# A change to a kernel

A Trainium2 kernel in Tile. Each change is traced through the code before it is run; then its result is given, and at the end why.

## The inputs

From the reference program:

~~~python
D_MODEL = 2048
BATCH = 1
SEQ = 256
DEPTH = 2
N_MIXERS = 4
HEADS_PER_GROUP = 4
GROUP_WIDTH = D_MODEL // N_MIXERS
HEAD_DIM = GROUP_WIDTH // HEADS_PER_GROUP
MIX_WIDTH = N_MIXERS * GROUP_WIDTH
ROPE_THETA = 10000.0
Q_BLOCK = 128
RET_CHUNK = 128
HGRN_CHUNK = 64
NSA_CMP_LEN = 32
NSA_CMP_STRIDE = 16
NSA_SLC_LEN = 64
NSA_TOPK = 16
NSA_WINDOW = 512
N_MEM = 256
XATTN_HEADS = 4
XATTN_DIM = 128
D_FF = 5632
CONV_WIDTH = 3
NORM_EPS = 1e-6
MASK_VALUE = -1e30
FORCED_SCORE = 1e4
MIN_FORGET = 1e-6
IN_COLS = 12 * GROUP_WIDTH + 6 * HEAD_DIM + 3 * HEADS_PER_GROUP
kernel_name = 'hybrid_parallel_head_groups_decoder'
_drawn_inputs = setup_inputs
def setup_inputs(seed: int = 0) -> dict:
    key = jax.random.key(seed)
    k = jax.random.split(key, 26)
    f32 = jnp.float32
    def normal(kk, shape, scale):
        return jax.random.normal(kk, shape, f32) * scale
    def gain(kk, shape):
        return 1.0 + 0.02 * jax.random.normal(kk, shape, f32)
    L = DEPTH
    XW = XATTN_HEADS * XATTN_DIM
    offset = jax.random.randint(k[2], (BATCH, 1), 0, 1024, dtype=jnp.int32)
    return {
        'x': normal(k[0], (BATCH, SEQ, D_MODEL), 1.0),
        'mem': normal(k[1], (BATCH, N_MEM, D_MODEL), 1.0),
        'positions': offset + jnp.arange(SEQ, dtype=jnp.int32)[None, :],
        'mix_norm': gain(k[3], (L, D_MODEL)),
        'w_in': normal(k[4], (L, D_MODEL, IN_COLS), D_MODEL ** -0.5),
        'ret_norm': gain(k[5], (L, GROUP_WIDTH)),
        'hgrn_lb_logits': normal(k[6], (L, GROUP_WIDTH), 0.5),
        'hgrn_norm': gain(k[7], (L, GROUP_WIDTH)),
        'nsa_pos_k': normal(k[8], (L, NSA_CMP_LEN, HEAD_DIM), 0.1),
        'nsa_pos_v': normal(k[9], (L, NSA_CMP_LEN, HEAD_DIM), 0.1),
        'nsa_w_ck': normal(k[10], (L, NSA_CMP_LEN, HEAD_DIM, HEAD_DIM), (NSA_CMP_LEN * HEAD_DIM) ** -0.5),
        'nsa_w_cv': normal(k[11], (L, NSA_CMP_LEN, HEAD_DIM, HEAD_DIM), (NSA_CMP_LEN * HEAD_DIM) ** -0.5),
        'w_out': normal(k[12], (L, MIX_WIDTH, D_MODEL), MIX_WIDTH ** -0.5),
        'xattn_norm': gain(k[13], (L, D_MODEL)),
        'mem_norm': gain(k[14], (L, D_MODEL)),
        'xattn_wq': normal(k[15], (L, D_MODEL, XW), D_MODEL ** -0.5),
        'xattn_wk': normal(k[16], (L, D_MODEL, XW), D_MODEL ** -0.5),
        'xattn_wv': normal(k[17], (L, D_MODEL, XW), D_MODEL ** -0.5),
        'xattn_wo': normal(k[18], (L, XW, D_MODEL), XW ** -0.5),
        'ffn_norm': gain(k[19], (L, D_MODEL)),
        'ffn_w_up': normal(k[20], (L, D_MODEL, 2 * D_FF), D_MODEL ** -0.5),
        'ffn_conv_w': normal(k[21], (L, CONV_WIDTH, 2 * D_FF), CONV_WIDTH ** -0.5),
        'ffn_conv_b': normal(k[22], (L, 2 * D_FF), 0.01),
        'ffn_w_down': normal(k[23], (L, D_FF, D_MODEL), D_FF ** -0.5),
        'final_norm': gain(k[24], (D_MODEL,)),
    }
def setup_inputs(seed=0):
    import zlib
    import numpy as np
    out = dict(_drawn_inputs(seed))
    spreads = {}
    factors = {'ret_norm': 6.309,
     'hgrn_norm': 6.772,
     'nsa_pos_k': 8.0,
     'xattn_norm': 8.0,
     'mem_norm': 8.0,
     'ffn_norm': 2.743,
     'ffn_conv_b': 5.695,
     'final_norm': 2.84}
    for name, (base, spread) in spreads.items():
        noise = np.random.default_rng([zlib.crc32(name.encode()), seed]).standard_normal(out[name].shape)
        drawn = base * np.exp(spread * noise) if base else spread * noise
        out[name] = jnp.asarray(drawn.astype(out[name].dtype))
    for name, factor in factors.items():
        out[name] = (out[name] * factor).astype(out[name].dtype)
    return out
~~~

## The kernel

This version passes the check below. Parts that the changes do not touch are left out, as marked.

~~~python
import math
from contextlib import ExitStack
import numpy as np
import concourse.bass as bass
import concourse.tile as tile
from concourse import mybir
F32 = mybir.dt.float32
F32R = mybir.dt.float32r
I32 = mybir.dt.int32
U8 = mybir.dt.uint8
AF = mybir.ActivationFunctionType
OP = mybir.AluOpType
AX = mybir.AxisListType
L = 2
S = 256
D = 2048
H = 4
KT = D // 128
FF = 5632
FT = FF // 128
EPS = 1e-6
SCALE = 128 ** -0.5
NEG = -1e30
ROUND = 1.5 * 2.0 ** 23
SEG = {}
# ... lines 26 to 31 left out
IN_GROUPS = (("gq", "B", ("gq",)), ("gf", "A", ("gf",)), ("gi", "A", ("gi",)),
# ... lines 33 to 36 left out
ROUNDS = (8, 8, 8, 6, 6, 8)
CHUNK = [(c * 512, c * 512 + 512) for c in range(4)]
def plan():
    units = []
    def add(name, l, ks, segs):
        units.append((name, l, tuple(ks), tuple(segs)))
    def add_b(name, l, o, first):
        for p, j in PAIR if first else APART:
            add(name, l, range(4 * j, 4 * j + 4), [(o + 256 * p, o + 256 * p + 256)])
    def add_up(l, g, j):
        add("ffn_w_up", l, range(4 * j, 4 * j + 4), [(o + g * 128, o + g * 128 + 128) for o in (0, FF)])
    for l in range(L):
        for _, kind, segs in IN_GROUPS:
# ... lines 50 to 81 left out
def ffn_order():
    order, g0 = [], 0
    down = []
    for n in ROUNDS:
        order += [("up", g, None) for g in (g0, g0 + 1)] if g0 else [("first", 0, None)]
        order += down
        order += [("up", g, None) for g in range(g0 + 2, g0 + n)]
        gs = list(range(g0 // 2, (g0 + n) // 2))
        down = [("down", gs, c) for c in range(4)]
        g0 += n
    order += [("down0", gs[:-1], 0), ("down0", gs[:-1], 1), ("down1", gs[-1:], 0), ("down1", gs[-1:], 1)]
    return order + down[2:]
APART = tuple((p, j) for p in range(2) for j in range(4))
PAIR = ((0, 0), (1, 0), (0, 1), (1, 1), (0, 2), (0, 3), (1, 2), (1, 3))
WO_ORDER = ((0, 0), (1, 0), (0, 1), (1, 1), (2, 0), (2, 1), (3, 0), (3, 1))
OUT_PAIRS = (4, 5, 6, 7, 2, 3, 0, 1)
def pairs(js):
    return [(2 * j, 2 * j + 1) for j in js]
def width(u):
    return len(u[2]) * sum(b - a for a, b in u[3])
PC = {}
_o = 0
for _n, _w in (("mix", 16), ("xattn", 16), ("mem", 16), ("ffn", 16), ("ret", 4), ("hgrn", 4),
               ("cw", 3 * 2 * FT), ("cb", 2 * FT), ("pk", 32), ("pv", 32)):
    PC[_n] = _o
    _o += _w
NPC = _o
def shape_consts():
    f = np.float32
    i = np.arange(128)
    c = {}
    lg = np.log1p(-np.exp2(-5.0 - np.arange(H)))
    rel = (i[None, :] - i[:, None]).astype(np.float64)
    dec = np.zeros((128, H, 2, 128))
    for h in range(H):
        dec[:, h, 0] = np.where(rel >= 0, np.exp(lg[h] * np.maximum(rel, 0)), 0.0)
        dec[:, h, 1] = np.exp(lg[h] * (rel + 128))
    ident = np.eye(128)
    ones = np.ones((128, 128))
    tri = (i[:, None] >= i[None, :]) * 1.0
    T = np.zeros((128, 8, 128))
    M = np.zeros((128, 5, 128), np.float32)
    for n in range(128):
# ... lines 125 to 129 left out
        M[n // 8 * 8:n, 0, n] = 1
        for e, b in enumerate((8, 16, 32, 64)):
            mid = n // (2 * b) * 2 * b + b
            for j in ((1 + e,) if b < 64 else (4, 6)):
# ... lines 134 to 136 left out
                    T[n + 1:mid, j, n] = 1
            if n >= mid:
                M[mid - b:mid, 1 + e, n] = 1
        T[n + 1:, 5, n] = 1
        T[:n + 1, 7, n] = 1
    sbm = np.where(i[:, None] < i[None, :], 0.0, NEG)
    cm = np.concatenate([np.zeros((128, 128)), np.where(i[None, :] > i[:, None], NEG, 0.0)], axis=1)
    last = np.arange(15) * 16 + 31
    ok = np.stack([last[None, :] <= (t * 128 + i)[:, None] for t in range(2)], axis=1)
    inv = (10000.0 ** (-(np.arange(64) / 64))).astype(f)
    half_pi = np.full((128, 1), np.pi / 2)
    parts = [("ident", ident), ("ones", ones), ("inv", np.broadcast_to(inv, (128, 64))), ("hpi", half_pi),
             ("tri", tri), ("dec", dec * SCALE), ("sbm", sbm), ("cm", cm),
             ("sel", (i[:, None] % 32 == np.arange(15)[None, :]) * 1.0), ("cadd", np.where(ok, 0.0, NEG)), ("cmul", ok * 1.0)]
    off, cols = {}, 0
    for n, a in parts:
        w = a.reshape(128, -1).shape[1]
        off[n] = (cols, w)
        cols += w
    big = np.concatenate([a.reshape(128, -1).astype(f) for _, a in parts], axis=1)
    return off, np.ascontiguousarray(big), np.concatenate([T, M], axis=1).astype(f)
TWO_PI = 2 * np.pi
def _center(v):
    r = math.fmod(v, TWO_PI)
    return r - TWO_PI if r > math.pi else r
def _split9(v):
    a = round(v * 512) / 512
    return a, v - a
C1 = _split9(_center(2.0 ** 22))
C0 = _split9(_center(2.0 ** 12))
TP = _split9(TWO_PI)
class Unit:
    __slots__ = ("off", "cols", "nk", "pe", "end", "ks", "raw", "hi", "lo", "at")
def body(ctx, tc, w, x, xt_in, mem, mem_t, pos, consts, masks, pars, lbl, wck, wcv, fnorm, out):
    nc = tc.nc
    AHEAD, HI, LO = 6, 3, 2
    off, _, _ = shape_consts()
    units_w = iter(plan())
    cursor = [0]
    sb = ctx.enter_context(tc.tile_pool(name="sb", bufs=1))
    pp = ctx.enter_context(tc.tile_pool(name="pp", bufs=4, space=bass.MemoryType.PSUM))
    ctx.enter_context(tc.manual_schedule())
    V, A, P, T = nc.vector, nc.scalar, nc.gpsimd, nc.tensor
    count = [0]
    def nm(p):
        count[0] += 1
        return f"{p}{count[0]}"
    def s_tile(shape):
        return sb.tile(shape, F32, name=nm("s"), tag="s", bufs=NS)
    def small(n):
        return sb.tile([128, n], F32, name=nm("m"), tag="m", bufs=32, padded_shape=[128, 16])
    def wk(shape):
        return pp.tile(shape, F32, name=nm("wk"), tag="wk", bufs=4)
    def acc(shape):
        return pp.tile(shape, F32, name=nm("acc"), tag="acc", bufs=4)
    def xt_tile(tag):
        return sb.tile([128, 2, 256], F32R, name=nm(tag), tag=tag, bufs=16)
    def f(ap):
        return ap.bitcast(F32)
    table = [None]
    TABLES = {AF.Exp: "natural_log_exp_and_others", AF.Ln: "natural_log_exp_and_others", AF.Silu: "silu_and_others",
              AF.Sin: "silu_and_others", AF.Sigmoid: "sigmoid_and_others"}
    def load_table(func):
        want = TABLES.get(func, table[0])
        if want != table[0]:
            A.preload_act_table_set(want)
            table[0] = want
    def act(o, i, func, scale=1.0, bias=0.0, accum=None):
        load_table(func)
        if accum is None:
            A.activation(o, i, func, bias=bias, scale=scale)
        else:
            A.activation(o, i, func, bias=bias, scale=scale, accum_out=accum)
    def tt(o, a, b, op):
        V.tensor_tensor(o, a, b, op=op)
    def stt(o, a, s, b, op0, op1):
        V.scalar_tensor_tensor(o, a, s, b, op0=op0, op1=op1)
    def ts(o, a, s1, s2, op0, op1=None):
        if op1 is None:
            V.tensor_scalar(o, a, s1, None, op0=op0)
        else:
            V.tensor_scalar(o, a, s1, s2, op0=op0, op1=op1)
    def hi_part(dst, ps, g=None):
        if g is None:
            A.copy(dst[:, 0, :], ps)
        else:
            act(dst[:, 0, :], ps, AF.Copy, scale=g)
    def lo_part(dst, ps, g=None):
        if g is None:
            tt(dst[:, 1, :], ps, f(dst[:, 0, :]), OP.subtract)
        else:
            stt(dst[:, 1, :], ps, g, f(dst[:, 0, :]), OP.mult, OP.subtract)
    held = [0]
    def bank(shape):
        while held[0] >= 4:
            yield
        held[0] += 1
        return wk(shape)
    def drop():
        held[0] -= 1
    def bc(ap, n):
        return ap[:, None, :].to_broadcast([128, n, ap.shape[-1]])
    ncst = sum(v[1] for v in off.values())
    cst = sb.tile([128, ncst], F32, name="cst", tag="cst")
    msk = sb.tile([128, 5, 128], U8, name="msk", tag="msk")
    seg = sb.tile([128, 1024], F32R, name="seg", tag="seg")
    cmps = sb.tile([128, 2, 128], F32, name="cmps", tag="cmps")
    P.memset(cmps, 0.0)
    def c(n, a=0, b=None):
        o, wd = off[n]
        return cst[:, o + a:o + (wd if b is None else b)]
    ident = c("ident")
    xs = [[sb.tile([128, 512], F32, name=f"x{t}{k}", tag=f"x{t}{k}") for k in range(4)] for t in range(2)]
    par = [sb.tile([128, NPC], F32, name=f"par{l}", tag="par", bufs=2) for l in range(L)]
    posi = sb.tile([128, 2], I32, name="posi", tag="posi")
    early = off["tri"][0]
    nc.sync.dma_start(par[0][:, 0:16], pars[0, :, 0:16])
    def turned(src, k, q):
        r = []
        for p in range(2):
            o = s_tile([128, 2, 256])
            q.dma_start(o, src[2 * k + p].rearrange("p (a b) -> p a b", a=2))
            r.append(o)
        return r
    def more(i):
        if i in (1, 3, 5, 7):
            k = i // 2
            for t in range(2):
                nc.sync.dma_start(xs[t][k], x[t * 128:(t + 1) * 128, k * 512:(k + 1) * 512])
        elif i == 6:
            nc.sync.dma_start(cst[:, 0:early], consts[:, 0:early])
            nc.sync.dma_start(posi, pos.rearrange("b (t p) -> p (b t)", p=128))
        elif i in (14, 16, 18, 20):
            g = (i - 14) // 2
            n = 4 if g < 3 else 1
            stage[g] = s_tile([128, n, 128])
            nc.sync.dma_start(stage[g], masks[:, 4 * g:4 * g + n])
        elif i in (19, 21, 23, 25):
            g = (i - 19) // 2
            j = stage.pop(g)
            if g < 2:
                A.copy(seg[:, 512 * g:512 * g + 512], j.rearrange("p a b -> p (a b)"))
            else:
                n = j.shape[1]
                P.tensor_copy(msk[:, 4 * g - 8:4 * g - 8 + n], j)
        elif i == 26:
            nc.sync.dma_start(par[0][:, 16:], pars[0, :, 16:])
        elif i == 32:
            nc.sync.dma_start(cst[:, early:], consts[:, early:])
        elif i == 100:
            nc.sync.dma_start(par[1], pars[1])
    stage = {}
    def pc(l, n, i):
        o = PC[n] + i
        return par[l][:, o:o + 1]
    tabs = sb.tile([128, 2, 2, 64], F32, name="tabs", tag="tabs")
    rtab = sb.tile([128, 2, 2, 64], F32, name="rtab", tag="rtab")
    front, lanes = [], [[], [], []]
    def start(gen):
        front.append(gen)
    def advance(gen):
        try:
            next(gen)
            return True
        except StopIteration:
            return False
    def staggered(gens, gap):
        live, n = [], 0
        gens = list(gens)
        while live or gens:
            if gens and n % gap == 0:
                live.append(gens.pop(0))
            live[:] = [g for g in live if advance(g)]
            n += 1
            yield
    def tick():
        front[:] = [g for g in front if advance(g)]
        for lane in lanes:
            if lane and not advance(lane[0]):
                lane.pop(0)
    units = []
    def unit(pe, end, ks):
        u = Unit()
        spec = next(units_w)
        u.off, u.nk = cursor[0], len(spec[2])
        u.cols = sum(b - a for a, b in spec[3])
        u.pe, u.end, u.ks = pe, end, ks
        u.raw = u.hi = u.lo = None
        cursor[0] += 128 * u.nk * u.cols
        units.append(u)
    def u_dma(u):
        n = u.nk * u.cols
        u.raw = sb.tile([128, n], F32, name=nm("raw"), tag="raw", bufs=AHEAD - LO + 1, padded_shape=[128, 1024])
        nc.sync.dma_start(u.raw, bass.AP(tensor=w.tensor, offset=u.off, ap=[[n, 128], [1, n]]))
    def u_hi(u):
        n = u.nk * u.cols
        u.hi = sb.tile([128, n], F32R, name=nm("hi"), tag="hi", bufs=HI + 1, padded_shape=[128, 1024])
        A.copy(u.hi, u.raw)
    def u_lo(u):
        n = u.nk * u.cols
        u.lo = sb.tile([128, n], F32R, name=nm("lo"), tag="lo", bufs=LO + 1, padded_shape=[128, 1024])
        tt(u.lo, u.raw, f(u.hi), OP.subtract)
        u.raw = None
    def mm_a(u, ps, xk, kk, n, first, last, rows=(0, 1)):
        hi = u.hi[:, kk * n:(kk + 1) * n]
        lo = u.lo[:, kk * n:(kk + 1) * n]
        for t in rows:
            xh = xk[:, 0, t * 128:(t + 1) * 128]
            xl = xk[:, 1, t * 128:(t + 1) * 128]
            T.matmul(ps[t][:, 0:n], lhsT=xh, rhs=hi, start=first, stop=False)
            T.matmul(ps[t][:, 0:n], lhsT=xh, rhs=lo, start=False, stop=False)
            T.matmul(ps[t][:, 0:n], lhsT=xl, rhs=hi, start=False, stop=last)
    def group_a(src, klists, n, end, st=None, first=True, last=True):
        st = {} if st is None else st
        z = len(klists) - 1
        for i, kl in enumerate(klists):
            def pe(u, i=i, kl=kl):
                if first and i == 0:
                    st["ps"] = [acc([128, 512]) for _ in range(2)]
                for j, k in enumerate(kl):
                    mm_a(u, st["ps"], src(k), j, n, first and i == 0 and j == 0,
                         last and i == z and j == len(kl) - 1)
            def done():
                start(end(st.pop("ps")))
            unit(pe, done if last and i == z else None, lambda kl=kl: tuple(src(k) for k in kl))
        return st
    def group_tail(src, klists, n, ends):
        st = {}
        z = len(klists) - 1
        late = []
        def products(u, kl, i, rows):
            for j, k in enumerate(kl):
                mm_a(u, st["ps"], src(k), j, n, i == 0 and j == 0, i == z and j == len(kl) - 1, rows)
        for i, kl in enumerate(klists):
            def pe(u, i=i, kl=kl):
                if i == 0:
                    st["ps"] = [acc([128, 512]) for _ in range(2)]
                if i < z - LO:
                    products(u, kl, i, (0, 1))
                elif i == z - LO:
                    late.extend((units[u.at + d], klists[i + d], i + d) for d in range(LO + 1))
                    late[:] = [(v, v.hi, v.lo, a, b) for v, a, b in late]
                    for v, _, _, a, b in late:
                        products(v, a, b, (0,))
                else:
                    for v, hi, lo, a, b in late:
                        v.hi, v.lo = hi, lo
                        products(v, a, b, (1,))
                    del late[:]
            def done(i=i):
                start(ends[i == z](st["ps"][i == z]))
            unit(pe, done if i in (z - LO, z) else None,
                 lambda i=i: tuple(src(k) for kl in (klists if i >= z - LO else klists[:i + 1]) for k in kl))
            units[-1].at = len(units) - 1
    def group_b(src, ends, order):
        sts = [{} for _ in ends]
        for g, i in order:
            def pe(u, i=i, st=sts[g]):
                if i == 0:
                    st["ps"] = [acc([128, 2, 256]) for _ in range(2)]
                for kk in range(4):
                    xk = src(4 * i + kk)
                    a, z = i == 0 and kk == 0, i == 3 and kk == 3
                    for q in range(2):
                        o = st["ps"][q]
                        at = kk * 256 + q * 128
                        T.matmul(o.rearrange("p a b -> p (a b)"), lhsT=u.hi[:, at:at + 128],
                                 rhs=xk.rearrange("p a b -> p (a b)"), start=a, stop=False)
                        T.matmul(o[:, 1, :], lhsT=u.lo[:, at:at + 128], rhs=xk[:, 0, :], start=False, stop=z)
            def done(st=sts[g], end=ends[g]):
                start(end(st.pop("ps")))
            unit(pe, done if i == 3 else None, lambda i=i: tuple(src(4 * i + kk) for kk in range(4)))
    def whole(ps):
        o = s_tile([128, 2, 256])
        for q in range(2):
            A.copy(o[:, q, :], ps[q][:, 1, :])
        yield
        for q in range(2):
            tt(o[:, q, :], ps[q][:, 0, :], o[:, q, :], OP.add)
        return o
    def rsqrt(ms, n, scale):
        m, y, z = small(n), small(n), small(n)
        ts(m, ms, scale, EPS, OP.mult, OP.add)
        yield
        act(y, m, AF.Ln)
        act(y, y, AF.Exp, scale=-0.5)
        yield
        tt(z, y, y, OP.mult)
        tt(z, z, m, OP.mult)
        ts(z, z, -0.5, 1.5, OP.mult, OP.add)
        tt(y, y, z, OP.mult)
        return y
    class Norm:
        def __init__(self, src, l, name, tag):
            self.src, self.l, self.name, self.tag = src, l, name, tag
            self.k = [None] * KT
            self.ss = None
            self.r = self.rb = None
        def squares(self, k, rows=(0, 1)):
            if self.ss is None:
                self.ss = sb.tile([128, 2, 4], F32, name=nm("ss"), tag="ss", bufs=2)
            for t in rows:
                act(s_tile([128, 512]), self.src(t, k), AF.Square, accum=self.ss[:, t, k:k + 1])
        def chunk(self, k):
            ps = []
            for p in range(2):
                o = yield from bank([128, 2, 256])
                for q in range(2):
                    for t in range(2):
                        T.transpose(o[:, q, t * 128:(t + 1) * 128],
                                    self.src(t, k)[:, (2 * p + q) * 128:(2 * p + q + 1) * 128], ident)
                    ps.append((o[:, q, :], 4 * k + 2 * p + q, xt_tile(self.tag)))
            yield
            for o, i, x_ in ps:
                hi_part(x_, o, pc(self.l, self.name, i))
            yield
            for o, i, x_ in ps:
                lo_part(x_, o, pc(self.l, self.name, i))
                self.k[i] = x_
            drop()
            drop()
        def chunk_of(self, k, tiles):
            ps = [(tiles[i // 2][:, i % 2, :], 4 * k + i, xt_tile(self.tag)) for i in range(4)]
            for o, i, x_ in ps:
                hi_part(x_, o, pc(self.l, self.name, i))
            yield
            for o, i, x_ in ps:
                lo_part(x_, o, pc(self.l, self.name, i))
                self.k[i] = x_
        def finish(self, rows=True, keep=None):
            tot = small(2)
            V.tensor_reduce(tot, self.ss, axis=AX.X, op=OP.add)
            y = yield from rsqrt(tot, 2, 1.0 / D)
            tag = keep or "r"
            r = sb.tile([128, 2], F32, name=nm("r"), tag=tag, bufs=1 if keep else 2)
            V.tensor_copy(r, y)
            if rows:
                dg = s_tile([128, 2, 128])
                for t in range(2):
                    ts(dg[:, t, :], ident, r[:, t:t + 1], None, OP.mult)
                yield
                ps = yield from bank([128, 256])
                T.matmul(ps, lhsT=c("ones"), rhs=dg.rearrange("p a b -> p (a b)"), start=True, stop=True)
                yield
                self.rb = sb.tile([128, 256], F32, name=nm("rb"), tag=tag + "b", bufs=1 if keep else 2)
                A.copy(self.rb, ps)
                drop()
            self.r = r
    def known(norm):
        while norm.r is None:
            yield
    def tables():
        pf = small(2)
        V.tensor_copy(pf, posi)
        n64 = lambda: s_tile([128, 2, 64])
        def rnd(o, a, s):
            ts(o, a, s, ROUND, OP.mult, OP.add)
            ts(o, o, -ROUND, None, OP.add)
        ang, n, lo = n64(), n64(), n64()
# ... lines 496 to 503 left out
        hi = n
# ... lines 505 to 529 left out
    def rope(ps, dst, t, nh):
        p = ps.rearrange("p (h x) -> p h x", h=nh)
        d = dst.rearrange("p (h x) -> p h x", h=nh)
        cs = bc(rtab[:, t, 0, :], nh)
        sn = bc(rtab[:, t, 1, :], nh)
        j = s_tile([128, nh, 128])
        tt(d[:, :, 0:64], p[:, :, 0:64], cs, OP.mult)
        tt(d[:, :, 64:128], p[:, :, 64:128], cs, OP.mult)
        tt(j[:, :, 0:64], p[:, :, 64:128], sn, OP.mult)
        tt(j[:, :, 64:128], p[:, :, 0:64], sn, OP.mult)
        tt(d[:, :, 0:64], d[:, :, 0:64], j[:, :, 0:64], OP.subtract)
        tt(d[:, :, 64:128], d[:, :, 64:128], j[:, :, 64:128], OP.add)
    def layer(l):
        W = {}
        nrm = W["nrm"] = NORM[l]
        src = lambda k: nrm.k[k]
        mix = [None] * 16
        W["mix"] = mix
        def need(*names):
            while any(n not in W for n in names):
                yield
        def rt(t):
            return nrm.r[:, t:t + 1]
        def ev_rb(name, scale=None):
            def ev(ps):
                o = yield from whole(ps)
                yield from known(nrm)
                if scale is None:
                    tt(o, o, bc(nrm.rb, 2), OP.mult)
                else:
                    stt(o, o, scale, bc(nrm.rb, 2), OP.mult, OP.mult)
                part = W.pop(name + "0", None)
                if part is None:
                    W[name + "0"] = o
                else:
                    W[name] = [part, o]
            return ev
        def ev_act(name, func):
            def ev(ps):
                yield from known(nrm)
                r = []
                for t in range(2):
                    o = s_tile([128, 512])
                    act(o, ps[t], func, scale=rt(t))
                    r.append(o)
                W[name] = r
            return ev
        def ev_gates(ps):
            yield from ()
            r = []
            for t in range(2):
                o = s_tile([128, 512])
                act(o, ps[t], AF.Silu, scale=rt(t))
                r.append(o)
            W["rg"], W["gg"] = r, W.pop("gx")
            for t in range(2):
                act(W["gg"][t], W["gg"][t], AF.Silu)
        def ev_rope(name):
            def ev(ps):
                yield from known(nrm)
                r = []
                for t in range(2):
                    o = s_tile([128, 512])
                    rope(ps[t], o, t, 4)
                    r.append(o)
                    yield
                W[name] = r
            return ev
# ... lines 598 to 617 left out
        def ev_k2(ps):
            yield from known(nrm)
            nv = s_tile([128, 2, 2, 128])
            for t in range(2):
                act(nv[:, t, 0, :], ps[t][:, 0:128], AF.Copy, scale=rt(t))
                act(nv[:, t, 1, :], ps[t][:, 256:384], AF.Copy, scale=rt(t))
                rope(ps[t][:, 128:256], W["nk"][t][:, 384:512], t, 1)
                yield
            W["nv"] = nv
        def to_feat(src_t, heads):
            ps = yield from bank([128, len(heads), 256])
            for q, h in enumerate(heads):
                for t in range(2):
                    T.transpose(ps[:, q, t * 128:(t + 1) * 128], src_t[t][:, h * 128:(h + 1) * 128], ident)
            yield
            o = s_tile([128, len(heads), 256])
            A.copy(o, ps)
            drop()
            return o
        def to_mix(y, heads, base, gname):
# ... lines 638 to 649 left out
            drop()
        def cols(h):
            return slice(h * 128, (h + 1) * 128)
        def hgrn():
# ... lines 654 to 698 left out
            for t in range(2):
                parts = [sb.tile([128, 512], F32R, name=nm("lg"), tag="s", bufs=NS) for _ in range(2)]
# ... lines 701 to 715 left out
            for p in range(2):
# ... lines 717 to 719 left out
                de = sb.tile([128, 4, 4, 128], F32, name=nm("de"), tag="de", bufs=1)
                db = sb.tile([128, 2, 4, 128], F32, name=nm("db"), tag="db", bufs=1)
# ... lines 722 to 869 left out
        def nsa():
# ... lines 871 to 883 left out
            def wload(i, g):
                t_ = s_tile([128, 4, 128])
                P.dma_start(t_, (wck, wcv)[i][l, 4 * g:4 * g + 4].rearrange("l d e -> d l e"))
                ws[i, g] = t_
# ... lines 888 to 901 left out
            kc = sb.tile([128, 15], F32, name=nm("kc"), tag="kc", bufs=1)
            vc = sb.tile([128, 128], F32, name=nm("vc"), tag="vc", bufs=1)
# ... lines 904 to 1024 left out
        def ret():
# ... lines 1026 to 1037 left out
            def score(h):
                qh, kh = qT[h // 2][:, h % 2, :], kT[h // 2][:, h % 2, :]
                ps = yield from bank([128, 384])
                T.matmul(ps[:, 0:256], lhsT=kh[:, 0:128], rhs=qh, start=True, stop=True)
                T.matmul(ps[:, 256:384], lhsT=kh[:, 128:256], rhs=qh[:, 128:256], start=True, stop=True)
                yield
                o = s_tile([128, 384])
                tt(o[:, 0:256], ps[:, 0:256], c("dec", 256 * h, 256 * h + 256), OP.mult)
                tt(o[:, 256:384], ps[:, 256:384], c("dec", 256 * h, 256 * h + 128), OP.mult)
                drop()
                st.append(o)
# ... lines 1049 to 1052 left out
            def out_pair(p):
# ... lines 1054 to 1060 left out
                stat = sb.tile([128, 4, 6], F32, name=nm("bs"), tag="bs", bufs=2)
                mv = sb.tile([128, 4, 2], F32, name=nm("mv"), tag="mv", bufs=2)
# ... lines 1063 to 1081 left out
        def sticks():
            yield from staggered([stick(h) for h in range(H)], 3)
        def begin():
            lanes[0].append(hgrn())
            lanes[1].append(nsa())
            lanes[2].append(sticks())
            lanes[2].append(ret())
# ... lines 1089 to 1101 left out
        def pe_first(u):
            begin()
            pe0(u)
        units[at0].pe = pe_first
        nx = Norm(lambda t, k: xs[t][k], l, "xattn", "xt")
        def add_chunk(k, norm, rows, after=None):
            def ev(ps):
                for t in range(2):
                    tt(xs[t][k], xs[t][k], ps[t], OP.add)
                yield
                start(norm.chunk(k))
                norm.squares(k)
                if k == 3:
                    yield
                    yield from norm.finish(rows)
                    if after:
                        after()
# ... lines 1119 to 1125 left out
        X = {}
        mtiles, mtok = {}, {}
        nm_ = Norm(lambda t, k: mtok[t, k], l, "mem", "mg")
        def memory():
            for k in range(2):
                mtiles[k] = turned(mem_t, k, P)
            yield
            for k in range(4):
                yield from nm_.chunk_of(k, mtiles.pop(k))
                if k < 2:
                    mtiles[k + 2] = turned(mem_t, k + 2, P)
# ... lines 1137 to 1151 left out
        def mem_known():
            while "r" not in MEM:
                yield
        X["q"], X["k"] = [], []
        def ev_xq(ps):
            o = yield from whole(ps)
            X["q"].append(o)
        def ev_xk(ps):
            o = yield from whole(ps)
            yield from mem_known()
            tt(o, o, bc(MEM["rb"], 2), OP.mult)
            X["k"].append(o)
            if len(X["k"]) == 2:
                yield
                X["p"] = {}
                rs = small(2)
                ts(rs, nx.r, SCALE, None, OP.mult)
                lanes[0].append(staggered([xsoft(h, rs) for h in range(H)], 1))
        X["v"] = {}
        def ev_xv(v):
            def ev(ps):
                yield from mem_known()
                o = s_tile([128, 2, 256])
                for t in range(2):
                    act(o[:, t, :], ps[t][:, 0:256], AF.Copy, scale=MEM["r"][:, t:t + 1])
                X["v"][v] = o
                for q in range(2):
                    start(xout(2 * v + q))
            return ev
# ... lines 1181 to 1211 left out
        def xout(h):
# ... lines 1213 to 1222 left out
            yield
            lo_part(o, po)
            drop()
            xo[h] = o
        at1 = len(units)
        group_b(lambda k: nx.k[k], [ev_xq] * 2, PAIR)
        group_b(lambda k: nm_.k[k], [ev_xk] * 2, APART)
# ... lines 1230 to 1232 left out
        if l == 0:
            hook(at1 - 14, lambda: start(mem_factor()))
        nf = Norm(lambda t, k: xs[t][k], l, "ffn", "xt")
        xsrc = lambda q: xo[q]
        wo = {}
        for k, j in WO_ORDER:
            wo[k] = group_a(xsrc, pairs([j]), 512, add_chunk(k, nf, True), st=wo.get(k), first=j == 0, last=j == 1)
        gts = {}
        def ev_up(g):
            def ev(ps):
                u = yield from whole(ps)
                yield from known(nf)
                tt(u, u, bc(nf.rb, 2), OP.mult)
                yield
                o = s_tile([128, 2, 256])
                for q in range(2):
                    ft = q * FT + g
                    act(o[:, q, :], u[:, q, :], AF.Identity, scale=pc(l, "cw", 4 * FT + ft), bias=pc(l, "cb", ft))
                yield
                for q in range(2):
                    ft = q * FT + g
                    stt(o[:, q, 1:256], u[:, q, 0:255], pc(l, "cw", 2 * FT + ft), o[:, q, 1:256], OP.mult, OP.add)
                    stt(o[:, q, 2:256], u[:, q, 0:254], pc(l, "cw", ft), o[:, q, 2:256], OP.mult, OP.add)
                yield
                act(o[:, 0, :], o[:, 0, :], AF.Silu)
                yield
                tt(o[:, 0, :], o[:, 0, :], o[:, 1, :], OP.mult)
                yield
                x_ = xt_tile("mg")
                hi_part(x_, o[:, 0, :])
                yield
                lo_part(x_, o[:, 0, :])
                gts[g] = x_
            return ev
        def ev_part(k):
            def ev(ps):
                yield from ()
                for t in range(2):
                    tt(xs[t][k], xs[t][k], ps[t], OP.add)
            return ev
        nn = None
        if l + 1 < L:
            nn = NORM[l + 1] = Norm(lambda t, k: xs[t][k], l + 1, "mix", "xt")
        def ev_last(k):
            return last_chunk(k) if nn is None else add_chunk(k, nn, True, lambda: scale_tables(nn))
        gsrc = lambda q: gts.get(q)
        tail = [FT // 2 - 1]
        part = {}
        for what, g, k in ffn_order():
            if what == "first":
                group_b(lambda q: nf.k[q], [ev_up(0), ev_up(1)], PAIR)
            elif what == "up":
                group_b(lambda q: nf.k[q], [ev_up(g)], APART[:4])
            elif what == "down" and g[-1] == tail[-1] and k == 3 and nn is None:
                group_tail(gsrc, pairs(g), 512, (last_rows(0), last_rows(1)))
            elif what == "down":
                group_a(gsrc, pairs(g), 512, ev_last(k) if g[-1] == tail[-1] else ev_part(k))
            elif what == "down0":
                part[k] = group_a(gsrc, pairs(g), 512, None, last=False)
            else:
                group_a(gsrc, pairs(g), 512, ev_last(k), st=part[k], first=False)
    fin = {}
    def last_chunk(k):
        def ev(ps):
            if k == 2:
                load_table(AF.Exp)
            if k == 0:
                fin["g"] = []
                for j in range(4):
                    g = s_tile([128, 512])
                    P.dma_start(g, bass.AP(tensor=fnorm.tensor, offset=j * 512, ap=[[0, 128], [1, 512]]))
                    fin["g"].append(g)
                fin["n"] = Norm(lambda t, q: xs[t][q], 0, None, None)
            n = fin["n"]
            for t in range(2):
                tt(xs[t][k], xs[t][k], ps[t], OP.add)
            yield
            n.squares(k)
            for t in range(2):
                tt(xs[t][k], xs[t][k], fin["g"][k], OP.mult)
        return ev
    def last_rows(t):
        def ev(ps):
            n = fin["n"]
            tt(xs[t][3], xs[t][3], ps, OP.add)
            n.squares(3, (t,))
            tot = small(1)
            V.tensor_reduce(tot, n.ss[:, t], axis=AX.X, op=OP.add)
            steps = rsqrt(tot, 1, 1.0 / D)
            while True:
                try:
                    next(steps)
                except StopIteration as e:
                    r = e.value
                    break
            for q in range(4):
                if q % 2 == 0:
                    act(xs[t][q], xs[t][q], AF.Copy, scale=r[:, 0:1])
                elif q == 1:
                    ts(xs[t][q], xs[t][q], r[:, 0:1], None, OP.mult)
                else:
                    stt(xs[t][q], xs[t][q], r[:, 0:1], fin["g"][q], OP.mult, OP.mult)
                nc.sync.dma_start(out[t * 128:(t + 1) * 128, q * 512:(q + 1) * 512], xs[t][q])
            yield from ()
        return ev
    def scale_tables(norm):
        for t in range(2):
            ts(rtab[:, t], tabs[:, t], norm.r[:, t:t + 1], None, OP.mult)
    hooks = {}
    def hook(i, fn):
        hooks.setdefault(i, []).append(fn)
    NORM, MEM, xT = {}, {}, {}
    def first_norm():
        n = NORM[0]
        for k in range(4):
            yield from n.chunk_of(k, xT.pop(k))
        for k in range(4):
            yield
            n.squares(k)
            yield
        yield from n.finish(True)
        yield from tables()
        scale_tables(n)
    NORM[0] = Norm(lambda t, k: xs[t][k], 0, "mix", "xt")
    for l in range(L):
        layer(l)
    n = len(units)
    for i in range(AHEAD):
        if i < 4:
            xT[i] = turned(xt_in, i, nc.sync)
        u_dma(units[i])
    load_table(AF.Exp)
    first = first_norm()
    next(first)
    u_hi(units[0])
    u_hi(units[1])
    next(first)
    start(first)
    u_hi(units[2])
    for i in range(LO):
        u_lo(units[i])
    for i in range(n):
        if i + AHEAD < n:
            u_dma(units[i + AHEAD])
        more(i)
        if i + HI < n:
            u_hi(units[i + HI])
        if i + LO < n:
            u_lo(units[i + LO])
        u = units[i]
        for _ in range(100):
            if None not in u.ks():
                break
            tick()
        u.pe(u)
        u.hi = u.lo = None
        tick()
        if u.end:
            u.end()
        for fn in hooks.get(i, ()):
            fn()
    for _ in range(400):
        if not front and not any(lanes):
            break
        tick()
NS = 20
def kernel(**inputs):
    import concourse.bacc as bacc
    from concourse.bass_utils import run_bass_kernel_spmd
    nc, arrays, _ = build(inputs)
    r = run_bass_kernel_spmd(nc, [arrays], core_ids=[0])
    return r.results[0]["out_0_dram"]
def host_arrays(inputs):
    inp = {k: np.asarray(v) for k, v in inputs.items()}
    units = plan()
    total = sum(128 * width(u) for u in units)
    w = np.empty(total, np.float32)
    o = 0
    for name, l, ks, segs in units:
        src = inp[name][l]
        n = sum(b - a for a, b in segs)
        size = 128 * len(ks) * n
        dst = w[o:o + size].reshape(128, len(ks), n)
        for i, k in enumerate(ks):
            at = 0
            for a, b in segs:
                dst[:, i, at:at + b - a] = src[k * 128:(k + 1) * 128, a:b]
                at += b - a
        o += size
    def cols(a):
        return a.reshape(L, -1, 128).transpose(0, 2, 1)
    pars = np.concatenate(
        [cols(inp["mix_norm"]), cols(inp["xattn_norm"]), cols(inp["mem_norm"]), cols(inp["ffn_norm"]),
         cols(inp["ret_norm"]), cols(inp["hgrn_norm"]), cols(inp["ffn_conv_w"]), cols(inp["ffn_conv_b"]),
         cols(inp["nsa_pos_k"]), cols(inp["nsa_pos_v"])], axis=2)
    _, big, masks = shape_consts()
    def turned(a):
        return a.T.reshape(8, 2, 128, S).transpose(0, 2, 1, 3).reshape(8, 128, 2 * S)
    return {"w": w, "x": inp["x"][0], "xt": turned(inp["x"][0]), "mem": inp["mem"][0], "memt": turned(inp["mem"][0]), "positions": inp["positions"], "consts": big,
            "masks": masks, "pars": pars, "hgrn_lb_logits": inp["hgrn_lb_logits"], "nsa_w_ck": inp["nsa_w_ck"],
            "nsa_w_cv": inp["nsa_w_cv"], "final_norm": inp["final_norm"]}
def build(inputs, bodyfn=body):
    import concourse.bacc as bacc
    nc = bacc.Bacc("TRN2", target_bir_lowering=False, num_devices=1)
    arrays, args = {}, []
    for name, a in host_arrays(inputs).items():
        a = np.ascontiguousarray(a)
        arrays[f"in_{name}_dram"] = a
        args.append(nc.dram_tensor(f"in_{name}_dram", a.shape, mybir.dt.from_np(a.dtype), kind="ExternalInput").ap())
    out = nc.dram_tensor("out_0_dram", (1, S, D), mybir.dt.from_np(np.dtype("float32")), kind="ExternalOutput").ap()
    with tile.TileContext(nc) as tc, ExitStack() as ctx:
        bodyfn(ctx, tc, *args, out.rearrange("b s d -> (b s) d"))
    return nc, arrays, out
~~~

## The check

Each version is built for the chip and then run in the instruction-level simulator with its race detector on. The run must end, and the outputs must be finite and agree with the reference within bounds. A version can fail by a data race, a semaphore race, a deadlock, NaN or inf, wrong values, a read of memory that it has not written, or a refusal by the build. The simulator fills memory that was never written with NaN and refuses most reads of bytes that still belong to an earlier tile. Tile gives a tile its slot at its first write; tiles of one tag take their slots in the order in which the code first writes them, while other ready work may be reordered; a deadlock over slots is found when the kernel is built.

## Change 1, to the kernel above

~~~diff
--- before.py
+++ after.py
@@ -146,6 +146,7 @@
     inv = (10000.0 ** (-(np.arange(64) / 64))).astype(f)
     half_pi = np.full((128, 1), np.pi / 2)
     parts = [("ident", ident), ("ones", ones), ("inv", np.broadcast_to(inv, (128, 64))), ("hpi", half_pi),
+             ("eps", np.full((128, 1), EPS)),
              ("tri", tri), ("dec", dec * SCALE), ("sbm", sbm), ("cm", cm),
              ("sel", (i[:, None] % 32 == np.arange(15)[None, :]) * 1.0), ("cadd", np.where(ok, 0.0, NEG)), ("cmul", ok * 1.0)]
     off, cols = {}, 0
@@ -250,7 +251,7 @@
     par = [sb.tile([128, NPC], F32, name=f"par{l}", tag="par", bufs=2) for l in range(L)]
     posi = sb.tile([128, 2], I32, name="posi", tag="posi")
     early = off["tri"][0]
-    nc.sync.dma_start(par[0][:, 0:16], pars[0, :, 0:16])
+    nc.scalar.dma_start(par[0][:, 0:16], pars[0, :, 0:16])
     def turned(src, k, q):
         r = []
         for p in range(2):
@@ -324,18 +325,24 @@
         u.raw = u.hi = u.lo = None
         cursor[0] += 128 * u.nk * u.cols
         units.append(u)
+    def parts_of(u):
+        n = u.nk * u.cols
+        return ((0, n // 2), (n // 2, n)) if u.off == 0 else ((0, n),)
     def u_dma(u):
         n = u.nk * u.cols
         u.raw = sb.tile([128, n], F32, name=nm("raw"), tag="raw", bufs=AHEAD - LO + 1, padded_shape=[128, 1024])
-        nc.sync.dma_start(u.raw, bass.AP(tensor=w.tensor, offset=u.off, ap=[[n, 128], [1, n]]))
+        for a, b in parts_of(u):
+            nc.sync.dma_start(u.raw[:, a:b], bass.AP(tensor=w.tensor, offset=u.off + a, ap=[[n, 128], [1, b - a]]))
     def u_hi(u):
         n = u.nk * u.cols
         u.hi = sb.tile([128, n], F32R, name=nm("hi"), tag="hi", bufs=HI + 1, padded_shape=[128, 1024])
-        A.copy(u.hi, u.raw)
+        for a, b in parts_of(u):
+            A.copy(u.hi[:, a:b], u.raw[:, a:b])
     def u_lo(u):
         n = u.nk * u.cols
         u.lo = sb.tile([128, n], F32R, name=nm("lo"), tag="lo", bufs=LO + 1, padded_shape=[128, 1024])
-        tt(u.lo, u.raw, f(u.hi), OP.subtract)
+        for a, b in parts_of(u):
+            tt(u.lo[:, a:b], u.raw[:, a:b], f(u.hi[:, a:b]), OP.subtract)
         u.raw = None
     def mm_a(u, ps, xk, kk, n, first, last, rows=(0, 1)):
         hi = u.hi[:, kk * n:(kk + 1) * n]
@@ -360,32 +367,39 @@
                 start(end(st.pop("ps")))
             unit(pe, done if last and i == z else None, lambda kl=kl: tuple(src(k) for k in kl))
         return st
-    def group_tail(src, klists, n, ends):
+    def group_tail(src, klists, n, end, half):
         st = {}
         z = len(klists) - 1
         late = []
-        def products(u, kl, i, rows):
+        w = n // 2
+        def products(hi, lo, kl, i, p):
             for j, k in enumerate(kl):
-                mm_a(u, st["ps"], src(k), j, n, i == 0 and j == 0, i == z and j == len(kl) - 1, rows)
+                xk = src(k)
+                a, b = i == 0 and j == 0, i == z and j == len(kl) - 1
+                t, c0, c1 = ((0, 0, n), (1, 0, w), (1, w, n))[p]
+                xh, xl = (xk[:, q, t * 128:(t + 1) * 128] for q in range(2))
+                o = st["ps"][p][:, 0:c1 - c0]
+                T.matmul(o, lhsT=xh, rhs=hi[:, j * n + c0:j * n + c1], start=a, stop=False)
+                T.matmul(o, lhsT=xh, rhs=lo[:, j * n + c0:j * n + c1], start=False, stop=False)
+                T.matmul(o, lhsT=xl, rhs=hi[:, j * n + c0:j * n + c1], start=False, stop=b)
         for i, kl in enumerate(klists):
             def pe(u, i=i, kl=kl):
                 if i == 0:
-                    st["ps"] = [acc([128, 512]) for _ in range(2)]
+                    st["ps"] = [acc([128, 512]), acc([128, 512]), wk([128, 512])]
                 if i < z - LO:
-                    products(u, kl, i, (0, 1))
+                    for p in range(3):
+                        products(u.hi, u.lo, kl, i, p)
                 elif i == z - LO:
-                    late.extend((units[u.at + d], klists[i + d], i + d) for d in range(LO + 1))
-                    late[:] = [(v, v.hi, v.lo, a, b) for v, a, b in late]
-                    for v, _, _, a, b in late:
-                        products(v, a, b, (0,))
-                else:
-                    for v, hi, lo, a, b in late:
-                        v.hi, v.lo = hi, lo
-                        products(v, a, b, (1,))
+                    late.extend((units[u.at + d].hi, units[u.at + d].lo, klists[i + d], i + d) for d in range(LO + 1))
+                    for p in range(2):
+                        for v in late:
+                            products(*v, p)
+                        end(0, None, st["ps"][0]) if p == 0 else half(st["ps"][1])
+                    for v in late:
+                        products(*v, 2)
+                    end(1, half, st["ps"][2])
                     del late[:]
-            def done(i=i):
-                start(ends[i == z](st["ps"][i == z]))
-            unit(pe, done if i in (z - LO, z) else None,
+            unit(pe, None,
                  lambda i=i: tuple(src(k) for kl in (klists if i >= z - LO else klists[:i + 1]) for k in kl))
             units[-1].at = len(units) - 1
     def group_b(src, ends, order):
@@ -414,17 +428,20 @@
         for q in range(2):
             tt(o[:, q, :], ps[q][:, 0, :], o[:, q, :], OP.add)
         return o
-    def rsqrt(ms, n, scale):
+    def rsqrt(ms, n, scale, more=None):
         m, y, z = small(n), small(n), small(n)
-        ts(m, ms, scale, EPS, OP.mult, OP.add)
+        more = c("eps") if more is None else more
+        act(y, ms, AF.Ln, scale=scale, bias=more)
+        ts(m, ms, scale, more, OP.mult, OP.add)
+        act(y, y, AF.Exp, scale=-0.5)
+        ts(m, m, -0.5, None, OP.mult)
         yield
-        act(y, m, AF.Ln)
-        act(y, y, AF.Exp, scale=-0.5)
-        yield
-        tt(z, y, y, OP.mult)
-        tt(z, z, m, OP.mult)
-        ts(z, z, -0.5, 1.5, OP.mult, OP.add)
-        tt(y, y, z, OP.mult)
+        if n == 1:
+            stt(z, y, m, y, OP.mult, OP.mult)
+        else:
+            tt(z, y, y, OP.mult)
+            tt(z, z, m, OP.mult)
+        stt(y, z, 1.5, y, OP.add, OP.mult)
         return y
     class Norm:
         def __init__(self, src, l, name, tag):
@@ -1284,7 +1301,7 @@
             elif what == "up":
                 group_b(lambda q: nf.k[q], [ev_up(g)], APART[:4])
             elif what == "down" and g[-1] == tail[-1] and k == 3 and nn is None:
-                group_tail(gsrc, pairs(g), 512, (last_rows(0), last_rows(1)))
+                group_tail(gsrc, pairs(g), 512, last_rows, last_half)
             elif what == "down":
                 group_a(gsrc, pairs(g), 512, ev_last(k) if g[-1] == tail[-1] else ev_part(k))
             elif what == "down0":
@@ -1311,30 +1328,39 @@
             for t in range(2):
                 tt(xs[t][k], xs[t][k], fin["g"][k], OP.mult)
         return ev
-    def last_rows(t):
-        def ev(ps):
-            n = fin["n"]
-            tt(xs[t][3], xs[t][3], ps, OP.add)
-            n.squares(3, (t,))
-            tot = small(1)
-            V.tensor_reduce(tot, n.ss[:, t], axis=AX.X, op=OP.add)
-            steps = rsqrt(tot, 1, 1.0 / D)
-            while True:
-                try:
-                    next(steps)
-                except StopIteration as e:
-                    r = e.value
-                    break
-            for q in range(4):
-                if q % 2 == 0:
-                    act(xs[t][q], xs[t][q], AF.Copy, scale=r[:, 0:1])
-                elif q == 1:
-                    ts(xs[t][q], xs[t][q], r[:, 0:1], None, OP.mult)
-                else:
-                    stt(xs[t][q], xs[t][q], r[:, 0:1], fin["g"][q], OP.mult, OP.mult)
-                nc.sync.dma_start(out[t * 128:(t + 1) * 128, q * 512:(q + 1) * 512], xs[t][q])
-            yield from ()
-        return ev
+    def last_half(ps):
+        x1, n = xs[1][3], fin["n"]
+        tt(x1[:, 0:256], x1[:, 0:256], ps[:, 0:256], OP.add)
+        act(s_tile([128, 256]), x1[:, 0:256], AF.Square, accum=n.ss[:, 1, 3:4])
+        so_far(1, 4)
+        tt(x1[:, 0:256], x1[:, 0:256], fin["g"][3][:, 0:256], OP.mult)
+    def so_far(t, k):
+        fin[t] = small(1)
+        V.tensor_reduce(fin[t], fin["n"].ss[:, t, 0:k], axis=AX.X, op=OP.add)
+        ts(fin[t], fin[t], 1.0 / D, EPS, OP.mult, OP.add)
+    def last_rows(t, half, ps):
+        at = 0 if half is None else 256
+        x3 = xs[t][3]
+        if half is None:
+            so_far(t, 3)
+        tt(x3[:, at:512], x3[:, at:512], ps[:, 0:512 - at], OP.add)
+        tot = small(1)
+        act(s_tile([128, 512 - at]), x3[:, at:512], AF.Square, accum=tot)
+        tt(x3[:, at:512], x3[:, at:512], fin["g"][3][:, at:512], OP.mult)
+        steps = rsqrt(tot, 1, 1.0 / D, fin[t])
+        while True:
+            try:
+                next(steps)
+            except StopIteration as e:
+                r = e.value
+                break
+        for q in (1, 0, 2, 3):
+            if q == 0:
+                act(xs[t][q], xs[t][q], AF.Copy, scale=r[:, 0:1])
+            else:
+                ts(xs[t][q], xs[t][q], r[:, 0:1], None, OP.mult)
+            (nc.scalar if q in (0, 3) else nc.sync).dma_start(out[t * 128:(t + 1) * 128, q * 512:(q + 1) * 512],
+                                                               xs[t][q])
     def scale_tables(norm):
         for t in range(2):
             ts(rtab[:, t], tabs[:, t], norm.r[:, t:t + 1], None, OP.mult)
@@ -1344,7 +1370,7 @@
     NORM, MEM, xT = {}, {}, {}
     def first_norm():
         n = NORM[0]
-        for k in range(4):
+        for k in range(1, 4):
             yield from n.chunk_of(k, xT.pop(k))
         for k in range(4):
             yield
@@ -1357,20 +1383,34 @@
     for l in range(L):
         layer(l)
     n = len(units)
-    for i in range(AHEAD):
-        if i < 4:
-            xT[i] = turned(xt_in, i, nc.sync)
-        u_dma(units[i])
+    xT[0] = turned(xt_in, 0, nc.scalar)
+    u_dma(units[0])
+    u_dma(units[1])
+    for i in range(1, 4):
+        xT[i] = turned(xt_in, i, nc.sync)
+        u_dma(units[i + 1])
+    u_dma(units[5])
     load_table(AF.Exp)
     first = first_norm()
-    next(first)
-    u_hi(units[0])
+    first_parts = parts_of(units[0])
+    u = units[0]
+    u.hi = sb.tile([128, 1024], F32R, name=nm("hi"), tag="hi", bufs=HI + 1)
+    u.lo = sb.tile([128, 1024], F32R, name=nm("lo"), tag="lo", bufs=LO + 1)
+    tiles = xT.pop(0)
+    for h, (a, b) in enumerate(first_parts):
+        xk = [xt_tile("xt") for _ in range(2)]
+        for i in range(2):
+            hi_part(xk[i], tiles[h][:, i, :], pc(0, "mix", 2 * h + i))
+        for i in range(2):
+            lo_part(xk[i], tiles[h][:, i, :], pc(0, "mix", 2 * h + i))
+            NORM[0].k[2 * h + i] = xk[i]
+        A.copy(u.hi[:, a:b], u.raw[:, a:b])
+        tt(u.lo[:, a:b], u.raw[:, a:b], f(u.hi[:, a:b]), OP.subtract)
+    u.raw = None
     u_hi(units[1])
-    next(first)
+    u_lo(units[1])
     start(first)
     u_hi(units[2])
-    for i in range(LO):
-        u_lo(units[i])
     for i in range(n):
         if i + AHEAD < n:
             u_dma(units[i + AHEAD])
~~~

### Trace

1. Hunks in order.
 - `shape_consts`: a one-column part "eps" is added before "tri". `cst` grows by 4 bytes per partition and `early` by one column.
 - `par[0][:, 0:16]` moves to the scalar queue.
 - `parts_of`, `u_dma`, `u_hi`, `u_lo`: the unit with `off == 0` is handled in two column halves (tags raw, hi, lo).
 - `group_tail`: three accumulators (two `acc`, one `wk`). The end work is called inside `pe` and no longer passes through `start`.
 - `rsqrt`: Ln takes its bias from an AP, there is one yield instead of two, and the algebra is folded.
 - `last_half`, `so_far`, `last_rows`: row tile 1 is finished in halves, with running sums in `fin[t]`.
 - `first_norm` starts at k=1, and the startup builds chunk 0 and unit 0 by hand.

2. "eps": who writes it before its first read? `more(6)` loads `cst[:, 0:early]`, and eps lies before "tri". In `first_norm`, ticks 1 to 4 do chunks 1 to 3, `squares(0..3)` come on ticks 5, 7, 9 and 11, and `finish` on tick 12. Each trip gives one tick, plus at most one extra if unit 1 wants chunk 1. Tick 12 then falls at trip 10 or 11, after `more(6)`. The squares read `xs[t][k]` at trip 3 or 4, then 5 or 6, 7 or 8, and 9 or 10. Their loads are at trips 1, 3, 5 and 7, so every one precedes its reader.

3. Startup, unit 0. If it is four k-tiles of 256 columns, n is 1024 and the parts are 0..512 and 512..1024. The list that fixes unit 0 is partly left out, but the `[128, 1024]` hi and lo tiles and the kk*256 addressing fit that size. The DRAM side starts at `u.off + a` with row step n, so both halves land in place. `tiles[h][:, i, :]` is k = 2h+i, matching `turned`. `NORM[0].k[0..3]` are set before unit 0's `ks`.

4. Can the startup queues block? Six raw tiles share five slots, so the DMA of unit 5 waits for the release of `units[0].raw`. That release needs `A.copy` and the subtract, which need unit 0's own two DMAs, xT[0] and par. The first are ahead on the sync queue; the other two are on the scalar queue. Nothing behind unit 5's DMA is needed, so there is no cycle. The hi slots (4) and lo slots (3) get the same 3 and 2 tiles before the loop as before.

5. `rsqrt` arithmetic. y = (scale·ms+more)^-0.5 and m = -0.5·(scale·ms+more). For n=1, `stt(z, y, m, y)` gives m·y², and the last stt gives (m·y²+1.5)·y: one Newton step, as before. For n>1 the two `tt` form the same product. The bias and second scalar are `[128,1]` SBUF fp32 operands, which the Trainium skill's ScalarE and VectorE pages both allow. Inner `more` shadows the function only locally.

6. `group_tail` size. The last round has 8 groups, so `gs` has 4 entries, klists has 4, z=3 and z-LO=1. Trip 0 runs products for p=0,1,2. Trip 1 gathers units at+0, +1 and +2; `u_lo(units[i + LO])` was emitted in that same trip before `pe`, so hi and lo exist. Trips 2 and 3 do nothing. Start is set at i=0, j=0 and stop at i=3, last j, per accumulator. Each accumulator is its own bank, so `first_mm` in one clears no bits of another. PSUM: two acc for chunk 3 beside two for chunk 2 fill the four slots, and one of four wk is used.

7. Who writes the columns that `so_far` reads? `last_rows(0, None, ...)` calls `so_far(0, 3)`, which reads `ss[:, 0, 0:3]`. Column 2 is written only by `n.squares(k)` in `last_chunk(2)`, which comes after that generator's `yield`. The order of units ends with `down[2:]`, that is chunk 2 and then chunk 3 at once.

8. Running the main loop by hand. Let m be the trip of chunk 2's last unit. The loop does `u.pe(u)`, then `tick()`, then `u.end()`.
 - Trip m: the end starts the chunk 2 generator, with nothing of it run yet.
 - Trip m+1 (tail i=0): pe does products. The tick runs the generator to its `yield`: `load_table` and the two adds into `xs[t][2]`.
 - Trip m+2 (tail i=1 = z-LO): `pe` comes before the trip's tick. Inside it `end(0, None, ...)` emits `so_far(0, 3)`.
 `squares(2)` is emitted only by the tick after that `pe`.

9. Could an extra tick close the gap? The loop ticks early only if `None` is in `u.ks()`. For tail i=1, `ks` returns gts of the last four pairs. The down1 units and chunk 2's four units already needed those same gts entries through `gsrc`, and `gts` is never emptied. So `ks` breaks at once and no tick is inserted. The removed `done` had deferred this work through `start`, so it ran after the tick that emits `squares(2)`.

10. What the read finds. The final norm's `ss` is a fresh tile of tag "ss", whose columns 0 and 1 are written by `squares(0)` and `squares(1)`. No instruction emitted before the reduce writes column 2. Tile derives its edges from accesses already traced, so the later write is only ordered after the read. The tag has `bufs=2` and several Norms have used it, so column 2 holds bytes of an earlier tile. The simulator refuses that. `so_far(1, 4)` does the same for row tile 1.

11. The same ordering harms `xs[t][2]` too: it is scaled and sent out before `fin["g"][2]` is multiplied in. That would be wrong values, but it comes after the reduce. The remaining `last_half` logic is sound: `ss[:, 1, 3:4]` is written by its own accumulating Square before the reduce.

12. Weighing: startup, eps, rsqrt and PSUM close by the lines quoted. The unwritten `ss` column follows from program order on every schedule and is met before the wrong store. The forecast is a refused read at `V.tensor_reduce(fin[t], ...ss[:, t, 0:k]...)`.

Verdict before the run: it reads memory that it has not written, or goes out of bounds (chance of passing: 4 in 100).

### Result

The version read memory that it had not written, or went out of bounds.

~~~text
RuntimeError: Attempt to read data for sbuf tensor ss4258_23432 (id: 3647) accessed memory that's potentially conflicting with
  - ss2903_15616 (line 454, 
~~~

## Trying a fix

Steps 7 to 10 found this fault. In the message, ss4258_23432 is the final norm's tile, whose column 2 is still unwritten. The bytes belong to the earlier ss2903_15616, apparently allocated at line 454, where the message is cut. `squares(2)` must be emitted before `so_far(0, 3)`.

~~~diff
--- before.py
+++ after.py
@@ -1324,5 +1324,6 @@
             for t in range(2):
                 tt(xs[t][k], xs[t][k], ps[t], OP.add)
-            yield
+            if k < 2:
+                yield
             n.squares(k)
             for t in range(2):
~~~

The tick of trip m+1 now emits chunk 2's adds, both squares and both multiplications by `fin["g"][2]`, before trip m+2 calls `end` and `half`. That also cures the early scaling of `xs[t][2]`. No tile or slot is added, and chunks 0 and 1 keep their yield and finish during chunk 2. The remaining risk is a fault in the new tail or its stores that the refused read had hidden. Chance of passing: 90 in 100.

The patched version passed the check.

The run confirms that the refused read of `ss` is gone and that the new tail passes in the simulator; the patched version was not run on a chip. The patch cures the fault, by emission order. It gives up only chunk 2's one-tick pause between adds and squares. Starting the tail's end work after the trip's tick, as before, would also do, but takes back part of the change.

## Why change 1 failed

The rule comes from the code and the message: `ss` must be written before it is read, and the simulator refuses bytes still belonging to an earlier tile. In the passing kernel `start(ends[...])` ran the end work in a later tick, after `squares(2)`.

A chip would be harmed (not run): by the code the reduce sums a stale column, and chunk 2 is stored without its final gain.

The trace in hindsight. The forecast before the run of the change was right. Steps 7 to 10 decided it, and they hold.

The recount agrees: 4 klists, z = 3, z - LO = 1; six raw tiles on five slots; `finish` on tick 12.

Step 11's second fault, chunk 2 stored before its gain, is real and absent in the patched version, since the same hunk moves the gain earlier. Steps 2 and 3 leaned on left-out unit lists, for unit 1's need of chunk 1 and unit 0's shape. The patched version settles the startup, eps, `rsqrt` and PSUM doubts for the simulator only.

To carry over. When end work moves from a deferred `start(...)` into `pe`, compare all its reads and writes, its stores included, with what generators paused at a `yield` have yet to emit, by running the loop's `pe`, `tick`, `end` order by hand.
